# A change to a kernel

A Trainium2 kernel in raw Bass. Each change is traced through the code before it is run; then its result is given, and at the end why.

## The inputs

From the reference program:

~~~python
D_MODEL = 1024
BATCH = 1
SEQ = 1024
DEPTH = 1
CHUNK = 128
A_WIDTH = D_MODEL
A_GROUPS = 8
A_GROUP_DIM = A_WIDTH // A_GROUPS
N_HEADS = 16
HEAD_DIM = 64
B_WIDTH = N_HEADS * HEAD_DIM
DILATED_PATTERNS = ((128, 1), (512, 4), (2048, 16))
BLOCK = 128
N_BRANCHES = 2
EPS = 1e-6
NEG_INF = -1e30
IN_COLS = 3 * A_WIDTH + 4 * B_WIDTH + N_BRANCHES * D_MODEL
DEPTH_2 = 2
N_A = DEPTH_2 // 2
N_B = DEPTH_2 - N_A
EXPAND = 2
D_INNER = EXPAND * D_MODEL
SSM_HEAD_DIM = 64
SSM_HEADS = D_INNER // SSM_HEAD_DIM
N_GROUPS = 4
HEADS_PER_GROUP = SSM_HEADS // N_GROUPS
D_STATE = 128
CONV_K = 4
CONV_DIM = D_INNER + 2 * N_GROUPS * D_STATE
IN_PROJ_DIM = 2 * D_INNER + 2 * N_GROUPS * D_STATE + SSM_HEADS
DT_MIN = 0.001
DT_MAX = 0.1
SB_HEAD_DIM = 64
SB_HEADS = D_MODEL // SB_HEAD_DIM
SB_WIDTH = SB_HEADS * SB_HEAD_DIM
SB_BLOCK = 128
PLE_DIM = 256
NORM_EPS = 1e-6
_drawn_inputs = setup_inputs
def setup_inputs(seed=0):
    out = dict(first_inputs(seed))
    for name, value in second_inputs(seed + 1).items():
        if name != "x":
            out[name + "_2"] = value
    return out
def setup_inputs(seed=0):
    import zlib
    import numpy as np
    out = dict(_drawn_inputs(seed))
    spreads = {}
    factors = {'g_v': 6.271,
     'm_conv_b_2': 5.911,
     'kv_norm_2': 4.08,
     'k_norm_2': 8.0,
     's_norm_2': 4.242,
     'q_norm_2': 8.0,
     'ple_norm_2': 5.928}
    for name, (base, spread) in spreads.items():
        noise = np.random.default_rng([zlib.crc32(name.encode()), seed]).standard_normal(out[name].shape)
        drawn = base * np.exp(spread * noise) if base else spread * noise
        out[name] = __import__('jax').numpy.asarray(drawn.astype(out[name].dtype))
    for name, factor in factors.items():
        out[name] = (out[name] * factor).astype(out[name].dtype)
    return out
~~~

## The kernel

This version passes the check below. Parts that the changes do not touch are left out, as marked.

~~~python
from contextlib import ExitStack
import numpy as np
import concourse.bass as bass
from concourse import mybir
F32 = mybir.dt.float32
F32R = mybir.dt.float32r
ALU = mybir.AluOpType
ACT = mybir.ActivationFunctionType
P = 128
S = 1024
DM = 1024
KT = DM // P
NC = S // P
H = 512
EPS = 1e-6
HEADS = 16
HD = 64
PAIRS = HEADS // 2
NEG = -1e30
GROUPS = 4
GT = 4
# ... lines 22 to 38 left out
class Kernel:
    def __init__(self, nc, ctx, io):
        self.nc, self.io = nc, io
        self.taken = []
        def sb(name, shape, dt=F32):
            return ctx.enter_context(nc.sbuf_tensor(name, shape, dt))
        self.ones = sb("ones", [P, P])
        self.ident = sb("ident", [P, P])
# ... lines 47 to 54 left out
        self.whi = sb("whi", [P, 2, 8, P], F32R)
        self.wlo = sb("wlo", [P, 2, 8, P], F32R)
        self.w_land = [ctx.enter_context(nc.semaphore(f"w_land{s}")) for s in range(2)]
        self.w_hi = ctx.enter_context(nc.semaphore("w_hi"))
        self.w_lo = ctx.enter_context(nc.semaphore("w_lo"))
    def semaphores(self, prefix):
        def sem(name):
            self.taken.append(self.nc.alloc_semaphore(prefix + name))
# ... lines 63 to 68 left out
    def gain(self, name, k):
        return self.vec[:, VEC[name] + k:VEC[name] + k + 1]
# ... lines 71 to 76 left out
        n0, count = FIRST[stage], STAGES[stage]
# ... lines 78 to 82 left out
    def split_hi(self, act, lap, s):
        act.wait_ge(self.w_land[s], 16 * lap + 16)
        act.activation(self.whi[:, s, :, :], self.wraw[:, s, :, :], ACT.Copy).then_inc(self.w_hi, 1)
    def split_lo(self, dve, lap, s):
        dve.wait_ge(self.w_hi, 2 * lap + (s + 1))
        dve.tensor_tensor(self.wlo[:, s, :, :], self.wraw[:, s, :, :],
                          self.whi[:, s, :, :].bitcast(F32), ALU.subtract).then_inc(self.w_lo, 1)
    def products(self, pe, out, s, w0, k, xhi, xlo, half, start, stop):
        cols = slice(half * H, half * H + H)
        pe.matmul(out, self.whi[:, s, w0, :], xhi[:, k, cols], start=start, stop=False)
        pe.matmul(out, self.whi[:, s, w0, :], xlo[:, k, cols], start=False, stop=False)
        return pe.matmul(out, self.wlo[:, s, w0, :], xhi[:, k, cols], start=False, stop=stop)
    def dense(self, pe, out, s, xhi, xlo, x_ready=None):
        for k in range(KT):
            if x_ready is not None:
                pe.wait_ge(x_ready, k + 1)
# ... lines 99 to 104 stand in the diff
            act.activation(xhi[:, k, :], src[:, k, :], ACT.Copy).then_inc(done, 1)
        else:
            act.activation(xhi[:, k, :], src[:, k, :], ACT.Copy, scale=self.gain(gain, k)).then_inc(done, 1)
    def tile_lo(self, dve, xlo, xhi, src, k, gain, hi_done, done):
        dve.wait_ge(hi_done, k + 1)
        high = xhi[:, k, :].bitcast(F32)
        if gain is None:
            dve.tensor_tensor(xlo[:, k, :], src[:, k, :], high, ALU.subtract).then_inc(done, 1)
        else:
            dve.scalar_tensor_tensor(xlo[:, k, :], src[:, k, :], self.gain(gain, k), high,
                                     ALU.mult, ALU.subtract).then_inc(done, 1)
# ... lines 116 to 165 left out
def stage_v(K, block, D, x_sb, xhi, xlo, vN):
    nc, n0 = K.nc, FIRST["v"]
    with ExitStack() as ctx:
        sem = K.semaphores("v_")
        turned = ctx.enter_context(nc.psum_tensor("v_turned", [P, S], F32))
        sums = ctx.enter_context(nc.psum_tensor("v_sums", [P, H], F32))
        scaled = ctx.enter_context(nc.sbuf_tensor("v_scaled", [P, 2, S], F32))
        x_hi, x_lo, sq_done, acc_done = sem("x_hi"), sem("x_lo"), sem("sq"), sem("acc")
        sums_done, root_done, rtok_done = sem("sums"), sem("root"), sem("rtok")
        spread_done, r_done = sem("spread"), sem("r")
        mm, evac, gelu, vsq, vacc = sem("mm"), sem("evac"), sem("gelu"), sem("vsq"), sem("vacc")
# ... lines 177 to 197 left out
        def _(pe):
            pe.wait_ge(const_land, 48)
            def input_tile(s, k):
                pe.wait_ge(x_lo, k + 1)
# ... lines 202 to 232 left out
            def tile(n, s):
                pe.wait_ge(K.w_lo, n + (n0 + 1))
                pe.wait_ge(evac, n - 1)
                K.dense(pe, D[:, s, :], s, xhi, xlo).then_inc(mm, 1)
# ... lines 237 to 329 left out
def stage_ug(K, block, before, D, xhi, xlo, vN, yhi, ylo):
    nc, io, n0 = K.nc, K.io, FIRST["ug"]
    ends, steps = before
    with ExitStack() as ctx:
# ... lines 334 to 341 left out
        mm, u_scaled, g_scaled, u_gelu, g_silu = sem("mm"), sem("us"), sem("gs"), sem("gelu"), sem("silu")
        ws_land, bs_land, select_go = sem("ws_land"), sem("bs_land"), sem("select_go")
        wm_done, v_scaled, mix, biased, uy, y_done = sem("wm"), sem("vs"), sem("mix"), sem("biased"), sem("uy"), sem("y")
        y_hi, y_lo = sem("y_hi"), sem("y_lo")
# ... lines 346 to 441 left out
    nc, n0 = K.nc, FIRST["pa"]
# ... lines 443 to 445 left out
        mm, g_scaled, g_sig, m_done, spilled = sem("mm"), sem("gs"), sem("sig"), sem("merged"), sem("spilled")
# ... lines 447 to 502 left out
        return dict(mm=mm, g_scaled=g_scaled, spilled=spilled)
# ... lines 504 to 517 left out
def half_done_slot(c, half):
    return SLOT_OF[(2 * c + half) * KT + KT - 1]
def stage_attention(K, block, before, D, xhi, xlo, stack, out, y_first, gates):
    nc, io = K.nc, K.io
    name = "att"
    n0 = FIRST[name]
    TK, TQ, TV, TG = range(4)
    with ExitStack() as ctx:
        sem = K.semaphores(name + "_")
        sb = lambda n, shape: ctx.enter_context(nc.sbuf_tensor(f"{name}_{n}", shape, F32))
# ... lines 528 to 547 left out
        dn, evac = sem("dn"), sem("evac")
# ... lines 549 to 586 left out
        def _(pool):
# ... lines 588 to 606 left out
            def split(p, c):
                K.split_lo(pool, 2 * p + (n0 // 2 + c // 2), c % 2)
# ... lines 609 to 637 left out
            pool.wait_ge(y_left, 16 * PAIRS)
        @block.tensor
        def _(pe):
            def units(p, a, b):
                for u in range(a, b):
# ... lines 643 to 649 left out
                    if k == KT - 1:
                        last.then_inc(dn, 1)
# ... lines 652 to 727 left out
        def _(act):
            def split(p, c):
                if not (isinstance(p, int) and p == 0 and c < 2):
                    act.wait_ge(dn, 8 * p + (2 * c - 2))
                K.split_hi(act, 2 * p + (n0 // 2 + c // 2), c % 2)
# ... lines 733 to 768 left out
            def pair(p, q, more):
                for slot in range(19):
# ... lines 771 to 780 left out
                    if slot == half_done_slot(0, 1) + 1:
                        split(p + 1, 2)
                    if slot == half_done_slot(1, 1) + 1:
                        split(p + 1, 3)
                    if more:
                        if slot == half_done_slot(TK, 1) + 1:
# ... lines 787 to 789 left out
                    if slot == half_done_slot(2, 1) + 1:
                        split(p + 2, 0)
# ... lines 792 to 796 left out
            split(0, 2)
            high(0, 0, TK)
            split(0, 3)
            high(0, 0, TQ)
            split(1, 0)
            for g in range(2):
# ... lines 803 to 808 stand in the diff
                cols = slice(half * H, half * H + H)
                dve.wait_ge(dn, 8 * p + (2 * c + half + 1))
                if c == TK and not (p == 0):
                    dve.wait_ge(k_lo, 2 * p)
# ... lines 813 to 815 left out
                if c == TQ and p < PAIRS:
# ... lines 817 to 820 left out
            def low_q(p, q, h):
                dve.wait_ge(q_hi, p + 1)
                rows_h = slice(HD * h, HD * h + HD)
                dve.tensor_tensor(stack[HD - HD * h:P - HD * h, q, h, :], qT[rows_h, :],
                                  stack[rows_h, q, h, :].bitcast(F32), ALU.subtract).then_inc(q_lo, 1)
# ... lines 826 to 843 left out
            def low_v(p, q, g):
# ... lines 845 to 848 left out
                dve.tensor_tensor(v1[:, q, 4 * g:4 * g + 4, 0:HD], v[:, :, HD:P],
                                  v1[:, q, 4 * g:4 * g + 4, HD:P].bitcast(F32), ALU.subtract).then_inc(v_lo, 1)
            def low_weights(p, u, g):
# ... lines 852 to 854 left out
                dve.tensor_tensor(w_low[:, n % 2, 0:cols], turned[n % 2][:, 0:cols],
                                  w_high[:, n % 2, 0:cols].bitcast(F32), ALU.subtract).then_inc(t_lo, 1)
# ... lines 857 to 895 left out
                if c == TQ:
                    for h in range(2):
                        low_q(0, 0, h)
            for g in range(2):
# ... lines 900 to 905 stand in the diff
    HALF = KT // 2
    with ExitStack() as ctx:
        sem = K.semaphores("pb_")
        D2, D3, D4 = (ctx.enter_context(nc.psum_tensor(f"pb_D{i}", [P, S], F32)) for i in (2, 3, 4))
        late = [t[:, :] for t in (D, D2, D3, D4)]
# ... lines 911 to 913 left out
        y_hi, y_lo, y_land = sem("y_hi"), sem("y_lo"), [sem(f"y_land{k}") for k in range(HALF)]
        mm, g_scaled, g_sig, prod, m_done, a_land = sem("mm"), sem("gs"), sem("sig"), sem("prod"), sem("merged"), sem("a_land")
# ... lines 916 to 933 left out
        def _(pe):
            def gate_tile(i):
                if i == 0:
                    pe.sem_inc(mm, 1)
                else:
                    pe.wait_ge(K.w_lo, 2 * i + (n0 + 1))
                    pe.wait_ge(g_scaled, i)
                    K.dense(pe, D[:, :], 0, xhi, xlo).then_inc(mm, 1)
            def early_tile(i):
# ... lines 943 to 949 stand in the diff
                    pe.wait_ge(g_scaled, HALF)
                if i == HALF + 1:
                    pe.wait_ge(prod, HALF)
                K.dense(pe, late[i - HALF], i % 2, yhi, ylo).then_inc(mm, 1)
# ... lines 954 to 959 left out
        def _(act):
            def early_tile(i):
                act.wait_ge(g_scaled, i + 1)
                act.activation(gate, gate, ACT.Sigmoid).then_inc(g_sig, 1)
                for s in range(2):
                    act.wait_ge(mm, 2 * i + s + 1)
                    K.split_hi(act, i + (n0 // 2 + 1), s)
            def late_tile(i):
                act.wait_ge(g_land[i % 2], 16 * ((i - HALF) // 2) + 16)
                act.activation(loaded_gate[i % 2], loaded_gate[i % 2], ACT.Sigmoid).then_inc(g_sig, 1)
                act.wait_ge(mm, HALF + i + 1)
                K.split_hi(act, n0 // 2 + HALF + (i - HALF) // 2 + 1, i % 2)
                for n in MERGED_PARTS[i]:
# ... lines 973 to 979 stand in the diff
                K.tile_hi(act, yhi, y, k, None, y_hi)
            for i in range(HALF):
                early_tile(i)
            for i in range(HALF, KT):
                late_tile(i)
        @block.vector
        def _(dve):
# ... lines 987 to 992 left out
            def early_tile(i):
# ... lines 994 to 996 left out
                K.split_lo(dve, i + (n0 // 2 + 1), 0)
                dve.wait_ge(mm, 2 * i + 2)
                merge_tile(i, gate, D2[:, :])
                K.split_lo(dve, i + (n0 // 2 + 1), 1)
            def late_tile(i):
                dve.wait_ge(mm, HALF + i + 1)
                merge_tile(i, loaded_gate[i % 2], late[i - HALF])
                K.split_lo(dve, n0 // 2 + HALF + (i - HALF) // 2 + 1, i % 2)
                for n in MERGED_PARTS[i]:
                    dve.wait_ge(o_hi, n + 1)
                    k = (HALF + n) % KT
# ... lines 1008 to 1014 stand in the diff
                early_tile(i)
            for i in range(HALF, KT):
                late_tile(i)
        return dict(mm=mm, prod=prod, o_lo=o_lo)
SH = 32
GH = SH // GROUPS
# ... lines 1021 to 1027 left out
class Decay:
    def __init__(self, nc, ctx, parts):
        sb = lambda n, shape, dt=F32: ctx.enter_context(nc.sbuf_tensor("decay_" + n, shape, dt))
        self.hi, self.lo, self.gain = parts
        self.tri, self.head, self.expA = sb("tri", [P, P]), sb("head", [P, 2, SH]), sb("expA", [P, SH])
def stage_out(K, block, before, f_sb, xhi, xlo, x_dram, decay):
    nc, io, n0, name = K.nc, K.io, FIRST["out"], "out"
    with ExitStack() as ctx:
        sem = K.semaphores(name + "_")
        D = ctx.enter_context(nc.psum_tensor(name + "_D", [P, 2, S], F32))
        raw = ctx.enter_context(nc.sbuf_tensor("decay_raw", [P, KT, SH], F32))
        mm, added = sem("mm"), sem("added")
        order = [(KT // 2 + i) % KT for i in range(KT)]
        sq_done, acc_done, landed, w_done = sem("sq"), sem("acc"), sem("landed"), sem("w_done")
# ... lines 1042 to 1050 left out
        def _(sp):
            sp.wait_ge(before["mm"], 3 * KT // 2)
            sp.dma_start(raw[:, :, :], io["w_dt"][:, :, :]).then_inc(landed, 16)
            sp.dma_start(decay.head[:, :, :], io["dt_head"][:, :].partition_broadcast(P)).then_inc(landed, 16)
            sp.dma_start(decay.tri[:, :], io["causal"][:, :]).then_inc(landed, 16)
# ... lines 1056 to 1068 left out
        def _(pe):
            for n in range(KT):
# ... lines 1071 to 1082 left out
                elif n < KT - 1:
                    K.dense(pe, D[:, n % 2, :], n % 2, xhi, xlo).then_inc(mm, 1)
# ... lines 1085 to 1089 left out
        def _(act):
            act.wait_ge(landed, 48)
            act.activation(decay.hi[:, :, :], raw[:, :, :], ACT.Copy).then_inc(w_done, 1)
            act.activation(decay.expA[:, :], decay.head[:, 1, :], ACT.Exp)
            for n in range(KT - 1):
# ... lines 1095 to 1097 left out
                for i in range(2):
                    if n >= 2:
                        act.wait_ge(acc_done, 2 * n + i - 3)
                    act.activation(K.sq[:, i, :] if n else accs[i][:, :], f_sb[:, n, :], ACT.Square,
                                   scale=K.gain("g_final", n) if i else 1.0).then_inc(sq_done, 1)
# ... lines 1103 to 1111 left out
def stage_ssm(K, block, before, xhi, xlo, f_sb, decay, dt, dte, acum, e_acum, e_end, acum_dram):
    nc, io, n0 = K.nc, K.io, FIRST["ssm"]
    out_mm, out_added, out_acc, x_free, add_tile = before
    with ExitStack() as ctx:
        sem = K.semaphores("ssm_")
        sb = lambda n, shape, dt=F32: ctx.enter_context(nc.sbuf_tensor("ssm_" + n, shape, dt))
        D = ctx.enter_context(nc.psum_tensor("ssm_D", [P, S], F32))
# ... lines 1119 to 1131 left out
        yhi = sb("yhi", [P, GT, S], F32R)
# ... lines 1133 to 1141 left out
        ylo = sb("ylo", [P, GT, S], F32R)
# ... lines 1143 to 1149 left out
        dn, evac = sem("dn"), sem("evac")
# ... lines 1151 to 1156 left out
        silu, yz, y_hi, y_lo = sem("silu"), sem("yz"), sem("y_hi"), sem("y_lo")
# ... lines 1158 to 1161 left out
        x_hi, x_lo, dt_mm, copied, stored = sem("x_hi"), sem("x_lo"), sem("dt_mm"), sem("copied"), sem("stored")
# ... lines 1163 to 1202 left out
        def _(pe):
# ... lines 1204 to 1283 left out
            def group(g):
# ... lines 1285 to 1330 left out
                for o in (3, 2, 0, 1):
# ... lines 1332 to 1335 left out
                    for k in range(GT - 1):
                        if o == 3:
                            pe.wait_ge(y_lo, 4 * g + (k + 1))
# ... lines 1339 to 1341 left out
                pe.wait_ge(y_lo, 4 * g + 4)
                for o in range(4):
                    out_products(o, GT - 1).then_inc(dn, 1)
                K.norm_spread(pe, pY, rtok_done, g + 1, spread_done)
                pe.wait_ge(st_done, STEPS * g + STEPS)
                for o in range(4, 2 * KT):
# ... lines 1348 to 1353 left out
                    last.then_inc(dn, 1)
# ... lines 1355 to 1357 left out
        def _(act):
            def split(g, m, outs):
                act.wait_ge(dn, OUTS * g + outs)
                K.split_hi(act, 7 * g + (n0 // 2 + m // 2), m % 2)
            def start():
                for k in range(KT):
# ... lines 1364 to 1369 left out
                    act.activation(xhi[:, k, :], f_sb[:, k, :], ACT.Copy, scale=decay.gain[:, k:k + 1]).then_inc(x_hi, 1)
                for i in range(2):
                    act.wait_ge(out_acc, 2 * (KT - 2) - 1 + i)
                    act.activation(K.sq[:, i, :], f_sb[:, KT - 1, :], ACT.Square,
                                   scale=K.gain("g_final", KT - 1) if i else 1.0).then_inc(sq_base, 1)
# ... lines 1375 to 1399 left out
            def group(g):
# ... lines 1401 to 1438 left out
                def high_y(k, cols):
                    act.sem_inc(high_go, 1)
                    return act.activation(yhi[:, k, cols], xs[:, k, cols], ACT.Copy,
# ... lines 1442 to 1446 left out
                for k in range(GT - 1):
                    act.wait_ge(yz_early, 3 * g + (k + 1))
                    high_y(k, slice(0, Y_EARLY)).then_inc(y_hi_early, 1)
                for k in range(GT - 1):
                    act.wait_ge(yz, 4 * g + (k + 1))
                    high_y(k, slice(Y_EARLY, S)).then_inc(y_hi, 1)
# ... lines 1453 to 1455 left out
                act.wait_ge(yz, 4 * g + GT)
                high_y(GT - 1, slice(0, S)).then_inc(y_hi, 1)
                square_y(2)
                square_y(GT - 1)
# ... lines 1460 to 1466 stand in the diff
            for g in range(GROUPS):
                group(g)
        @block.vector
        def _(dve):
            def split(g, m):
                K.split_lo(dve, 7 * g + (n0 // 2 + m // 2), m % 2)
            def scale(g, o, dst, half):
                cols = slice(half * H, half * H + H)
                dve.wait_ge(dn, OUTS * g + (o + 1))
# ... lines 1476 to 1481 left out
            def start():
                for k in range(KT):
                    if k == KT - 1:
                        add_tile(dve, k)
                    dve.wait_ge(x_hi, k + 1)
                    dve.scalar_tensor_tensor(xlo[:, k, :], f_sb[:, k, :], decay.gain[:, k:k + 1],
                                             xhi[:, k, :].bitcast(F32), ALU.mult, ALU.subtract).then_inc(x_lo, 1)
# ... lines 1489 to 1583 left out
            def group(g):
# ... lines 1585 to 1611 left out
                for slot in range(10):
# ... lines 1613 to 1623 left out
                    if slot == 7:
                        dve.wait_ge(y_turned, 8 * g + 7)
                        for k in range(GT - 1):
                            gate_y(k, slice(0, Y_EARLY)).then_inc(yz_early, 1)
# ... lines 1628 to 1638 left out
                for k in range(GT - 1):
                    dve.wait_ge(y_hi, 4 * g + (k + 1))
                    low_y(k, late).then_inc(y_lo, 1)
# ... lines 1642 to 1644 left out
                gate_y(GT - 1, slice(0, S)).then_inc(yz, 1)
                split(g, 11)
                dve.wait_ge(y_hi, 4 * g + GT)
                low_y(GT - 1, slice(0, S)).then_inc(y_lo, 1)
# ... lines 1649 to 1660 left out
                for j in range(KT):
                    for half in range(2):
                        cols = slice(half * H, half * H + H)
                        dve.wait_ge(dn, OUTS * g + (20 + 2 * j + half + 1))
                        dve.tensor_tensor(tmp[:, cols], banks[2 * j + half], Rg[:, cols],
# ... lines 1666 to 1672 stand in the diff
            for q in (xd, y_done, y_turned):
                dve.sem_inc(q, 1)
            start()
            for g in range(GROUPS):
                group(g)
        @block.gpsimd
        def _(pool):
            def group(g):
                for c in range(STEPS):
# ... lines 1682 to 1686 left out
                    for b in ([0, 1] if c == 0 else [c + 1] if c + 1 < NC else []):
                        pool.wait_ge(row_land[b % 2], 64 * g + (16 * (b // 2) + 16))
                        pool.sem_inc(select_go, 1)
                        pool.affine_select(out=E[b % 2], in_=E[b % 2], compare_op=ALU.is_ge, fill=NEG, base=0,
# ... lines 1691 to 1696 stand in the diff
                q_parts=16, q_square=16, q_sum=17)
def stage_embed(K, block, xhi, xlo, f_sb, unused):
    nc, io, name = K.nc, K.io, "ple0"
    n0 = FIRST[name]
    KP = 2
    with ExitStack() as ctx:
        sem = K.semaphores(name + "_")
        sb = lambda n, shape, dt=F32: ctx.enter_context(nc.sbuf_tensor(f"{name}_{n}", shape, dt))
        D = ctx.enter_context(nc.psum_tensor(name + "_D", [P, 2, S], F32))
        pP = ctx.enter_context(nc.psum_tensor(name + "_pP", [P, 2, S], F32))
        p_raw, p_hi, p_lo = unused[:, 0:KP, :], sb("p_hi", [P, KP, S], F32R), sb("p_lo", [P, KP, S], F32R)
        w_raw = unused[:, KP:2 * KP, :].rearrange("p a (b m) -> p (a b) m", m=P)
        w_raw = w_raw.rearrange("p (j k) m -> p j k m", k=KP)
        w_hi, w_lo = sb("w_hi", [P, KT, KP, P], F32R), sb("w_lo", [P, KT, KP, P], F32R)
# ... lines 1711 to 1713 left out
        landed, parts, p_lows = sem("landed"), sem("parts"), sem("p_lows")
        mm, pm, scaled, sig, gated, added = sem("mm"), sem("pm"), sem("scaled"), sem("sig"), sem("gated"), sem("added")
        x_hi, x_lo, sq_done, acc_done = sem("x_hi"), sem("x_lo"), sem("sq"), sem("acc")
# ... lines 1717 to 1746 left out
        def _(sp):
            sp.dma_start(p_raw[:, :, :], io["pT"][0].rearrange("(k p) t -> p k t", p=P)).then_inc(landed, 16)
            sp.dma_start(w_raw[:, :, :, :], io["w_ple"][0].rearrange("j p k m -> p j k m")).then_inc(landed, 16)
            K.load_ahead(sp, name)
        @block.tensor
        def _(pe):
            def embed(j):
                s = j % 2
                if j >= 2:
                    pe.wait_ge(gated, j - 1)
                for k in range(KP):
                    for half in range(2):
                        cols = slice(half * H, half * H + H)
                        pe.matmul(pP[:, s, cols], w_hi[:, j, k, :], p_hi[:, k, cols], start=k == 0, stop=False)
                        pe.matmul(pP[:, s, cols], w_hi[:, j, k, :], p_lo[:, k, cols], start=False, stop=False)
                        last = pe.matmul(pP[:, s, cols], w_lo[:, j, k, :], p_hi[:, k, cols],
                                         start=False, stop=k == KP - 1)
                last.then_inc(pm, 1)
            for j in range(KT):
                s = j % 2
                if j == KT - 1:
                    embed(j)
# ... lines 1769 to 1784 stand in the diff
                    last = K.products(pe, D[:, 1, half * H:half * H + H], 1, k, k, xhi, xlo, half, k == 0, k == KT - 1)
                last.then_inc(x_free if k < KT - 1 else mm, 1)
        @block.scalar
# ... lines 1788 to 1802 stand in the diff
        @block.gpsimd
        def _(pool):
            for n in range(1, KT - 2):
                sum_square(pool, n)
        @block.vector
# ... lines 1808 to 1823 stand in the diff
        steps = dict(sigmoid=sigmoid, square=square, sum_square=sum_square, scale=scale, weigh=weigh)
        return ends, steps
def stage_stick(K, block, before, xhi, xlo, f_sb, f_dram, stack, out, embed):
    nc, io = K.nc, K.io
    name = "stick"
    ends, steps = before
    n0 = FIRST[name]
    TK, TV, TQ, TG = range(4)
    with ExitStack() as ctx:
        sem = K.semaphores(name + "_")
        sb = lambda n, shape: ctx.enter_context(nc.sbuf_tensor(f"{name}_{n}", shape, F32))
        ps = lambda n, cols: ctx.enter_context(nc.psum_tensor(f"{name}_{n}", [P, cols], F32))
        D = ps("D", S)
# ... lines 1837 to 1850 left out
        keep = sb("keep", [P, 2, S + 1])
# ... lines 1852 to 1855 left out
        gains = sb("gains", [P, 1])
        select = sb("select", [P, 2])
        first = sb("first", [P, S])
        kT = K.sq[:, 0, :]
        kRaw, square, kN = K.sq[:, 0, :], K.sq[:, 1, :], K.sq[:, 1, :]
        dn, evac = sem("dn"), sem("evac")
# ... lines 1862 to 1866 left out
        landed, masks, w_gain, recip = sem("landed"), sem("masks"), sem("w_gain"), sem("recip")
        turn, t_hi, t_lo, pv = sem("turn"), sem("t_hi"), sem("t_lo"), sem("pv")
        y_part, y_add, y_out, silu, gated = sem("y_part"), sem("y_add"), sem("y_out"), sem("silu"), sem("gated")
        x_hi, x_lo, sums_done, root_done = sem("x_hi"), sem("x_lo"), sem("sums"), sem("root")
# ... lines 1871 to 1881 left out
        def _(sp):
            sp.wait_ge(ends["added"], KT)
            sp.dma_start(select[:, :], io["select"][:, :]).then_inc(landed, 16)
# ... lines 1885 to 1895 left out
            sp.wait_ge(qk, 16 * (PAIRS - 1))
# ... lines 1897 to 1903 left out
            for j in range(KT):
                sp.wait_ge(e_copy, 2 * j + 2)
                sp.dma_start(embed[j, :, :], K.sq[:, j % 2, :]).then_inc(e_left[j % 2], 16)
                if j == KT - 3:
                    sp.wait_ge(qk, 16 * PAIRS)
# ... lines 1909 to 1913 left out
        def output_parts(act, k):
            if k < KT - 1:
                act.wait_ge(y_land[k], 16)
            else:
                act.wait_ge(y_out, PAIRS)
            if k == KT // 2:
                act.wait_ge(e_mm, 2 * KT)
            src = f_sb[:, k, :] if k < KT - 1 else y_sb[:, :]
            act.activation(xhi[:, k, :], src, ACT.Copy).then_inc(o_hi, 1)
        def output_low_parts(dve, k):
            src = f_sb[:, k, :] if k < KT - 1 else y_sb[:, :]
            dve.wait_ge(o_hi, k + 1)
            dve.tensor_tensor(xlo[:, k, :], src, xhi[:, k, :].bitcast(F32), ALU.subtract).then_inc(o_lo, 1)
        @block.tensor
        def _(pe):
            def units(p, a, b):
                for u in range(a, b):
# ... lines 1931 to 1937 left out
                    if k == KT - 1:
                        last.then_inc(dn, 1)
            def first_units(half, k0, k1):
                for k in range(k0, k1):
                    pe.wait_ge(x_lo, k + 1)
                    last = K.products(pe, D[:, half * H:half * H + H], 0, k, k, xhi, xlo, half, k == 0, k == KT - 1)
                if k1 == KT:
                    last.then_inc(dn, 1)
# ... lines 1946 to 2023 left out
            def embed_half(n):
                j, half = n // 2, n % 2
                if n == 0:
                    pe.wait_ge(e_low, 2)
                    pe.wait_ge(evac, 8 * PAIRS + 2)
# ... lines 2029 to 2072 left out
            pe.wait_ge(masks, 4)
# ... lines 2074 to 2077 left out
        def _(act):
            def split(p, c):
                if not (isinstance(p, int) and p == 0 and c < 2):
                    act.wait_ge(dn, 8 * p + (2 * c - 2))
                if not (isinstance(p, int) and p == PAIRS):
                    act.wait_ge(w_gain, 4 * p + (c + 1))
                K.split_hi(act, 2 * p + (n0 // 2 + c // 2), c % 2)
# ... lines 2085 to 2163 left out
            def ahead(p, q, slot):
                if slot == half_done_slot(0, 1) + 1:
                    split(p, 2)
                if slot == half_done_slot(1, 1) + 1:
                    split(p, 3)
                if slot == AUX_SLOT["q_sum"]:
                    square_of(p, q, 1)
                    split(p + 1, 0)
                aux(p, q, slot)
            def pair(p, q, more):
                for slot in range(19):
# ... lines 2175 to 2180 left out
                    if slot == 1:
                        gate(p, q)
                        split(p + 1, 1)
                    if not more:
                        if slot in (2, 3):
                            act.wait_ge(e_land, 32)
                            act.wait_ge(dn, 8 * PAIRS)
# ... lines 2188 to 2200 stand in the diff
                        output_parts(act, k)
            act.sem_inc(sig, 1)
            act.wait_ge(ends["mm"], KT - 1)
            split(0, 0)
            for k in range(KT - 1):
                act.wait_ge(ends["x_free"], k + 1)
                K.tile_hi(act, xhi, f_sb, k, None, x_hi)
            steps["sigmoid"](act, KT - 1)
            act.wait_ge(ends["mm"], KT)
            split(0, 1)
            steps["square"](act, KT - 1)
            K.tile_hi(act, xhi, f_sb, KT - 1, None, x_hi)
            K.norm_root(act, pV, DM, sums_done, root_done)
            act.wait_ge(masks, 4)
# ... lines 2215 to 2217 left out
            for p in range(PAIRS):
                pair(p, p % 2, p < PAIRS - 1)
        @block.vector
        def _(dve):
            def split(p, c):
                K.split_lo(dve, 2 * p + (n0 // 2 + c // 2), c % 2)
            def scale(p, q, c, half):
                cols = slice(half * H, half * H + H)
                dve.wait_ge(dn, 8 * p + (2 * c + half + 1))
# ... lines 2227 to 2233 left out
            def products(p, r):
# ... lines 2235 to 2238 left out
                dve.tensor_tensor_scan(k, k, first[:, S - n:S][:, ::-1], 0.0, ALU.mult, ALU.max).then_inc(scan, 1)
            def low_v(p, q, g):
# ... lines 2241 to 2244 left out
                dve.tensor_tensor(v1[:, q, 4 * g:4 * g + 4, 0:HD], v[:, :, HD:P],
                                  v1[:, q, 4 * g:4 * g + 4, HD:P].bitcast(F32), ALU.subtract).then_inc(v_lo, 1)
            def low_weights(p, u, g):
# ... lines 2248 to 2250 left out
                dve.tensor_tensor(w_low[:, n % 2, 0:cols], turned[n % 2][:, 0:cols],
                                  w_high[:, n % 2, 0:cols].bitcast(F32), ALU.subtract).then_inc(t_lo, 1)
# ... lines 2253 to 2264 left out
            def norm_k(p, g):
                dve.wait_ge(k_spread, 2 * p + (g + 1))
                k = kRaw[:, g * H:g * H + H]
                dve.scalar_tensor_tensor(k, k, gains[:, 0:1], pV[:, :], ALU.mult, ALU.mult).then_inc(k_done, 1)
# ... lines 2269 to 2274 left out
            def low_q(p, q, h):
                dve.wait_ge(q_hi, p + 1)
                rows_h = slice(HD * h, HD * h + HD)
                dve.tensor_tensor(stack[HD - HD * h:P - HD * h, q, h, :], qT[rows_h, :],
                                  stack[rows_h, q, h, :].bitcast(F32), ALU.subtract).then_inc(q_lo, 1)
# ... lines 2280 to 2293 left out
            def ahead(p, q, slot):
# ... lines 2295 to 2298 left out
                if slot == 2 and p > 0:
                    split(p, 1)
                if slot == half_done_slot(0, 1) + 1:
                    split(p, 2)
                if slot == half_done_slot(1, 1) + 1:
                    split(p, 3)
                aux(p, q, slot)
            def pair(p, q, more):
                for slot in range(19):
# ... lines 2308 to 2313 left out
                    if not more and slot == 2:
                        split(p + 1, 1)
                    if not more and slot in (3, 4):
                        dve.wait_ge(e_high, slot - 2)
                        dve.tensor_tensor(e_lo[slot - 3], e_raw[slot - 3], e_hi[slot - 3].bitcast(F32),
# ... lines 2319 to 2329 stand in the diff
                        output_low_parts(dve, k)
            dve.sem_inc(evac, 2)
            dve.sem_inc(t_lo, 2)
            dve.sem_inc(y_add, 1)
            split(0, 0)
            for k in range(KT - 2):
                K.tile_lo(dve, xlo, xhi, f_sb, k, None, x_hi, x_lo)
            steps["scale"](dve, KT - 1)
            K.tile_lo(dve, xlo, xhi, f_sb, KT - 2, None, x_hi, x_lo)
            steps["weigh"](dve, KT - 1)
            split(0, 1)
            steps["sum_square"](dve, KT - 1)
# ... lines 2342 to 2354 stand in the diff
        @block.gpsimd
        def _(pool):
            def gain(p, c):
                n = (p + (n0 // 4)) * 2 + c // 2
                pool.wait_ge(K.w_land[c % 2], 16 * n + 16)
                g = K.vec[:, VEC["kv_norm"]:VEC["kv_norm"] + KT] if c in (TK, TV) else \
                    K.vec[:, VEC["s_norm"]:VEC["s_norm"] + KT]
                tile = K.wraw[:, c % 2, :, :]
                pool.tensor_tensor(tile, tile, g.unsqueeze(2).to_broadcast([P, KT, P]), ALU.mult).then_inc(w_gain, 1)
            def weigh(p, r):
# ... lines 2365 to 2369 left out
                pool.tensor_tensor(row, row,
                                   keep[:, r % 2, S - n + 1:S + 1], ALU.mult).then_inc(ex, 1)
# ... lines 2372 to 2377 left out
            def low_k(p, q):
# ... lines 2379 to 2381 left out
                for h in range(2):
                    rows_h = slice(HD * h, HD * h + HD)
                    pool.tensor_tensor(k_low[rows_h, h, :], kT[rows_h, :],
                                       stack[rows_h, q, 2 + h, :].bitcast(F32), ALU.subtract).then_inc(k_lo, 1)
# ... lines 2386 to 2423 left out
            pool.wait_ge(masks, 4)
# ... lines 2425 to 2449 left out
def stage_sout(K, block, before, xhi, xlo, h, f_dram):
    nc, n0 = K.nc, FIRST["sout"]
    with ExitStack() as ctx:
        sem = K.semaphores("sout_")
        D = ctx.enter_context(nc.psum_tensor("sout_D", [P, 2, S], F32))
        mm, added, sq_done, acc_done, x_free = sem("mm"), sem("added"), sem("sq"), sem("acc"), sem("x_free")
# ... lines 2456 to 2483 left out
        def _(pe):
            pe.wait_ge(before["e_copy"], 2 * KT)
            for n in range(KT):
                pe.wait_ge(K.w_lo, n0 + n + 1)
                if n == 1:
                    pe.wait_ge(before["sig"], 16 * PAIRS + 1)
                if n >= 2:
                    pe.wait_ge(added, n - 1)
                if n < KT - 1:
                    K.dense(pe, D[:, n % 2, :], n % 2, xhi, xlo, before["o_lo"] if n == 0 else None).then_inc(mm, 1)
# ... lines 2494 to 2515 left out
def stage_last(K, block, before, xhi, xlo, h, product, embed, out):
    nc, io, name = K.nc, K.io, "ple1"
    n0 = FIRST[name]
    ends, steps = before
    with ExitStack() as ctx:
        sem = K.semaphores(name + "_")
        D = ctx.enter_context(nc.psum_tensor(name + "_D", [P, 2, S], F32))
        spread = ctx.enter_context(nc.psum_tensor(name + "_spread", [P, S], F32))
        sums = ctx.enter_context(nc.psum_tensor(name + "_sums", [P, H], F32))
        gate = K.sq
        mm, scaled, sig, gated, added = sem("mm"), sem("scaled"), sem("sig"), sem("gated"), sem("added")
        x_hi, x_lo, sums_done, root_done = sem("x_hi"), sem("x_lo"), sem("sums"), sem("root")
# ... lines 2528 to 2531 left out
        def _(sp):
            for q in ends["e_left"]:
                sp.wait_ge(q, 16 * (KT // 2))
            for j in range(KT):
                sp.dma_start(product[:, j, :], embed[j, :, :]).then_inc(e_land[j], 16)
# ... lines 2537 to 2601 left out
def bass_program(nc, io, out):
    with ExitStack() as ctx:
        K = Kernel(nc, ctx, io)
        def tensors(stack, *names, dt=F32):
            return [stack.enter_context(nc.sbuf_tensor(n, [P, KT, S], dt)) for n in names]
# ... lines 2607 to 2609 left out
        embed = nc.dram_tensor("embed", (KT, P, S), F32, kind="Internal").ap()
# ... lines 2611 to 2614 left out
        with ExitStack() as b1:
# ... lines 2616 to 2618 left out
            with ExitStack() as b2:
# ... lines 2620 to 2622 left out
                with nc.Block() as block:
                    with nc.psum_tensor("a_D", [P, 2, S], F32) as D:
# ... lines 2625 to 2627 left out
                        with ExitStack() as b3:
                            yhi, ylo = tensors(b3, "ya_hi", "ya_lo", dt=F32R)
# ... lines 2630 to 2634 left out
                with nc.Block() as block, ExitStack() as b3:
                    with bank, ExitStack() as b4:
                        yhi, ylo = tensors(b4, "yb_hi", "yb_lo", dt=F32R)
                        before = stage_pb(K, block, D, xhi, xlo, y_dram, y, yhi, ylo, branch_a, gates, y)
                    with ExitStack() as shared:
                        parts = [shared.enter_context(nc.sbuf_tensor("decay_" + n, [P, KT, SH], F32R)) for n in ("hi", "lo")]
                        parts.append(shared.enter_context(nc.sbuf_tensor("decay_gain", [P, KT], F32)))
# ... lines 2642 to 2648 left out
                with nc.Block() as block:
                    with nc.sbuf_tensor("ple_in", [P, 4, S], F32) as unused:
# ... lines 2651 to 2693 left out
    put("q_g", np.tile(a["q_norm_2"][0], 2))
    put("k_g", np.tile(a["k_norm_2"], 2))
# ... lines 2696 to 2714 left out
~~~

## The check

Each version is built for the chip and then run in the instruction-level simulator with its race detector on. The run must end, and the outputs must be finite and agree with the reference within bounds. A version can fail by a data race, a semaphore race, a deadlock, NaN or inf, wrong values, a read of memory that it has not written, or a refusal by the build. The simulator fills memory that was never written with NaN and refuses most reads of bytes that still belong to an earlier tile.

## Change 1, to the kernel above

~~~diff
--- before.py
+++ after.py
@@ -99,6 +99,18 @@
             for half in range(2):
                 last = self.products(pe, out[:, half * H:half * H + H], s, k, k, xhi, xlo, half,
                                      k == 0, k == KT - 1)
+        return last
+    def dense_by_parts(self, pe, out, s, xhi, xlo, hi_ready, lo_ready):
+        for k in range(KT):
+            pe.wait_ge(hi_ready, k + 1)
+            for half in range(2):
+                cols = slice(half * H, half * H + H)
+                pe.matmul(out[:, cols], self.whi[:, s, k, :], xhi[:, k, cols], start=k == 0, stop=False)
+                pe.matmul(out[:, cols], self.wlo[:, s, k, :], xhi[:, k, cols], start=False, stop=False)
+            pe.wait_ge(lo_ready, k + 1)
+            for half in range(2):
+                cols = slice(half * H, half * H + H)
+                last = pe.matmul(out[:, cols], self.whi[:, s, k, :], xlo[:, k, cols], start=False, stop=k == KT - 1)
         return last
     def tile_hi(self, act, xhi, src, k, gain, done):
         if gain is None:
@@ -803,6 +815,7 @@
                 high_v(0, 0, g)
             for p in range(PAIRS):
                 pair(p, p % 2, p < PAIRS - 1)
+            split(PAIRS + 1, 1)
         @block.vector
         def _(dve):
             def scale(p, q, c, half):
@@ -900,6 +913,8 @@
                 low_v(0, 0, g)
             for p in range(PAIRS):
                 pair(p, p % 2, p < PAIRS - 1)
+            dve.wait_ge(dn, 8 * (PAIRS + 1) + 1)
+            K.split_lo(dve, 2 * (PAIRS + 1) + n0 // 2, 1)
 MERGED_PARTS = {4: (0, 1, 2), 5: (3, 4), 6: (5,), 7: (6, 7)}
 def stage_pb(K, block, D, xhi, xlo, y_dram, y, yhi, ylo, spill, gates, merged):
     nc, n0 = K.nc, FIRST["pb"] + 4
@@ -943,7 +958,10 @@
                 pe.wait_ge(K.w_lo, 2 * i + (n0 + 2))
                 if i >= 1:
                     pe.wait_ge(prod, i)
-                K.dense(pe, D2[:, :], 1, yhi, ylo, y_lo if i == 0 else None).then_inc(mm, 1)
+                if i == 0:
+                    K.dense_by_parts(pe, D2[:, :], 1, yhi, ylo, y_hi, y_lo).then_inc(mm, 1)
+                else:
+                    K.dense(pe, D2[:, :], 1, yhi, ylo).then_inc(mm, 1)
             def late_tile(i):
                 pe.wait_ge(K.w_lo, n0 + HALF + i + 1)
                 if i == HALF:
@@ -973,7 +991,6 @@
                     act.wait_ge(m_done, n + 2)
                     k = (HALF + n) % KT
                     act.activation(xhi[:, k, :], merged[:, k, :], ACT.Copy).then_inc(o_hi, 1)
-            K.split_hi(act, n0 // 2, 1)
             for k in range(KT):
                 if k >= HALF:
                     act.wait_ge(y_land[k - HALF], 16)
@@ -1008,7 +1025,6 @@
                     dve.tensor_tensor(xlo[:, k, :], merged[:, k, :], xhi[:, k, :].bitcast(F32),
                                       ALU.subtract).then_inc(o_lo, 1)
             dve.sem_inc(m_done, 1)
-            K.split_lo(dve, n0 // 2, 1)
             for k in range(KT):
                 K.tile_lo(dve, ylo, yhi, y, k, None, y_hi, y_lo)
             for i in range(HALF):
@@ -1460,7 +1476,7 @@
                 act.wait_ge(sums_done, g + 1)
                 act.activation(K.root[:, :], pCB[:, 0:NC], ACT.Sqrt, scale=1.0 / GC,
                                bias=K.eps[:, 0:1]).then_inc(root_done, 1)
-                for m in range(4):
+                for m in range(4 if g < GROUPS - 1 else 3):
                     split(g, 12 + m, 24 + 4 * m)
             act.sem_inc(cb_copy, 1)
             start()
@@ -1666,7 +1682,7 @@
                                           ALU.mult).then_inc(evac, 1)
                         dve.wait_ge(evac, OUTS * g + (20 + 2 * j + half + 3))
                         dve.tensor_tensor(f_sb[:, j, cols], f_sb[:, j, cols], tmp[:, cols], ALU.add).then_inc(scaled, 1)
-                    if j % 2 == 1:
+                    if j % 2 == 1 and not (g == GROUPS - 1 and j == KT - 1):
                         split(g, 12 + j // 2)
                     dve.wait_ge(scaled, 16 * g + (2 * j + 2))
             dve.sem_inc(evac, 2)
@@ -1691,6 +1707,7 @@
                                            pattern=[[0, GH], [1, P]], channel_multiplier=-1).then_inc(sel, 1)
             for g in range(GROUPS):
                 group(g)
+PARTS_SLOT = 11
 EMBED_HALVES = {4: (0,), 5: (1,), 6: (2,), 7: (3,), 8: (4,), 9: (5,), 10: (6,), 11: (7,), 12: (8,), 13: (9,),
             14: (10,), 15: (11,), 16: (12,), 17: (13,), 18: (14, 15)}
 AUX_SLOT = dict(k_square=5, k_sum=6, k_wide=8, k_spread0=9, k_spread1=10, v_turn0=12, v_turn1=13, k_parts=11, k_low=17,
@@ -1769,16 +1786,18 @@
                 pe.wait_ge(K.w_lo, n0 + j + 1)
                 if j >= 2:
                     pe.wait_ge(scaled, j - 1)
-                if j < KT - 1:
-                    K.dense(pe, D[:, s, :], s, xhi, xlo, x_lo if j == 0 else None).then_inc(mm, 1)
                 if j == 0:
-                    pe.wait_ge(p_lows, 2)
+                    K.dense_by_parts(pe, D[:, s, :], s, xhi, xlo, x_hi, x_lo).then_inc(mm, 1)
+                elif j < KT - 1:
+                    K.dense(pe, D[:, s, :], s, xhi, xlo).then_inc(mm, 1)
                 if j == 1:
                     pe.wait_ge(acc_done, KT)
                     K.norm_sums(pe, sums, sums_done)
+                    pe.wait_ge(p_lows, 2)
+                    embed(0)
                     K.norm_spread(pe, spread, rtok_done, 1, spread_done)
                     pe.wait_ge(r_done, 1)
-                if j < KT - 1:
+                if 0 < j < KT - 1:
                     embed(j)
             for k in range(KT):
                 for half in range(2):
@@ -1788,15 +1807,18 @@
         def _(act):
             for k in range(KT):
                 K.tile_hi(act, xhi, f_sb, k, name, x_hi)
+            K.split_hi(act, n0 // 2, 1)
             act.wait_ge(landed, 32)
             act.activation(p_hi[:, :, :], p_raw[:, :, :], ACT.Copy).then_inc(parts, 1)
             act.activation(w_hi[:, :, :, :], w_raw[:, :, :, :], ACT.Copy).then_inc(parts, 1)
             for k in range(KT):
                 K.square(act, f_sb[:, k, :], k, sq_done, acc_done)
+            act.wait_ge(mm, 1)
+            K.split_hi(act, n0 // 2 + 1, 0)
             K.norm_root(act, sums, DM, sums_done, root_done)
             for n in range(KT - 1):
                 sigmoid(act, n)
-                if n < KT - 2:
+                if 0 < n < KT - 2:
                     act.wait_ge(mm, n + 1)
                     K.split_hi(act, n // 2 + (n0 // 2 + 1), n % 2)
                 square(act, n)
@@ -1808,16 +1830,19 @@
         def _(dve):
             for k in range(KT):
                 K.tile_lo(dve, xlo, xhi, f_sb, k, name, x_hi, x_lo)
+            K.split_lo(dve, n0 // 2, 1)
+            dve.wait_ge(parts, 1)
+            dve.tensor_tensor(p_lo[:, :, :], p_raw[:, :, :], p_hi[:, :, :].bitcast(F32), ALU.subtract).then_inc(p_lows, 1)
             dve.wait_ge(parts, 2)
-            dve.tensor_tensor(p_lo[:, :, :], p_raw[:, :, :], p_hi[:, :, :].bitcast(F32), ALU.subtract).then_inc(p_lows, 1)
             dve.tensor_tensor(w_lo[:, :, :, :], w_raw[:, :, :, :], w_hi[:, :, :, :].bitcast(F32),
                               ALU.subtract).then_inc(p_lows, 1)
             K.sum_squares(dve, KT, sq_done, acc_done)
+            K.split_lo(dve, n0 // 2 + 1, 0)
             K.norm_recip(dve, root_done, rtok_done)
             K.norm_copy(dve, spread, spread_done, r_done)
             for n in range(KT - 1):
                 scale(dve, n)
-                if n < KT - 2:
+                if 0 < n < KT - 2:
                     K.split_lo(dve, n // 2 + (n0 // 2 + 1), n % 2)
                 weigh(dve, n)
         ends = dict(mm=mm, pm=pm, scaled=scaled, gated=gated, added=added, acc=new_acc, x_free=x_free)
@@ -2188,13 +2213,13 @@
                             act.activation(e_hi[slot - 2], e_raw[slot - 2], ACT.Copy).then_inc(e_high, 1)
                         for n in EMBED_HALVES.get(slot - 1, ()):
                             embed_copy(n)
+                        if PARTS_SLOT <= slot < PARTS_SLOT + KT // 2:
+                            output_parts(act, slot - PARTS_SLOT)
                     if more:
                         ahead(p + 1, 1 - q, slot)
                 if not more:
                     for n in EMBED_HALVES[18]:
                         embed_copy(n)
-                    for k in range(KT // 2):
-                        output_parts(act, k)
                 part_y(p, 7)
                 if not more:
                     for k in range(KT // 2, KT):
@@ -2319,11 +2344,10 @@
                                           ALU.subtract).then_inc(e_low, 1)
                     if more:
                         ahead(p + 1, 1 - q, slot)
+                    elif PARTS_SLOT < slot <= PARTS_SLOT + KT // 2:
+                        output_low_parts(dve, slot - PARTS_SLOT - 1)
                 if more:
                     scale(p + 1, 1 - q, 3, 1)
-                else:
-                    for k in range(KT // 2):
-                        output_low_parts(dve, k)
                 add_y(p, 7)
                 if not more:
                     for k in range(KT // 2, KT):
@@ -2342,13 +2366,14 @@
             K.tile_lo(dve, xlo, xhi, f_sb, KT - 1, None, x_hi, x_lo)
             K.norm_recip(dve, root_done, rtok_done)
             K.norm_copy(dve, scores, spread_done, r_done)
-            dve.wait_ge(landed, 16)
-            dve.memset(first[:, 0:S - P], 0.0).then_inc(masks, 1)
-            dve.tensor_copy(first[:, S - P:S], K.ident[:, :]).then_inc(masks, 1)
-            dve.memset(keep[:, :, S:S + 1], 0.0).then_inc(masks, 1)
-            dve.tensor_tensor(gains[:, :], K.gain("q_g", 0), K.gain("k_g", 0), ALU.mult).then_inc(masks, 1)
             for slot in range(19):
                 ahead(0, 0, slot)
+                if slot == half_done_slot(0, 0) + 1:
+                    dve.wait_ge(landed, 16)
+                    dve.memset(first[:, 0:S - P], 0.0).then_inc(masks, 1)
+                    dve.tensor_copy(first[:, S - P:S], K.ident[:, :]).then_inc(masks, 1)
+                    dve.memset(keep[:, :, S:S + 1], 0.0).then_inc(masks, 1)
+                    dve.tensor_tensor(gains[:, :], K.gain("q_g", 0), K.gain("k_g", 0), ALU.mult).then_inc(masks, 1)
             scale(0, 0, 3, 1)
             for p in range(PAIRS):
                 pair(p, p % 2, p < PAIRS - 1)
~~~

### Trace

1. Hunks, in order.
 - `dense_by_parts` is new: whi·xhi and wlo·xhi after `hi_ready`, whi·xlo after `lo_ready`.
 - Attention ACT adds `split(PAIRS + 1, 1)`; attention DVE adds a wait for dn 73 and `split_lo` slot 1.
 - pb: early tile 0 uses the new function with y_hi, y_lo; its slot-1 splits go.
 - ssm: the last group drops split 15 on ACT and DVE.
 - `PARTS_SLOT = 11` is new.
 - ple0: tile 0 goes by parts, embed(0) moves to j == 1, slot-1 splits enter, and the split of tile 2 moves up.
 - stick: output parts 0..3 move to slots 11..14 (ACT) and 12..15 (DVE); the masks block moves into the ahead loop.

2. `dense_by_parts`. Each half is one 512-column fp32 bank. At k=0 each bank gets `start=True` once, on its first product; the other five products of k=0 have False. At k=7 each bank's last product has stop. In a middle trip, k=3, the waits are 4 and 4. The three products per k are those of `products`, in another order. `first_mm` clears one 2 KiB bank, as the Trainium skill's PSUM page says, so the second half's start cannot harm the first half. `last` is the final matmul and matmuls complete in order, so mm covers everything.

3. Attention split index. `split(9, 1)` on ACT waits dn 8·9+0 = 72 and uses lap 18 + n0//2, slot 1: local tile 37. In pb `n0 = FIRST["pb"] + 4`, and the removed call was `K.split_hi(act, n0 // 2, 1)`. Attention already runs `split(p + 2, 0)` at p=7, tile 36, and pb's `gate_tile(0)` only does `pe.sem_inc(mm, 1)`. So tile 36 is multiplied in attention, pb's n0 is attention's plus 36, and the laps agree.

4. Can dn reach 73? Tiles 0..35 give 72 increments; tile 36 adds one per half through `last.then_inc(dn, 1)`. The calling lines are left out, but pb's skipped gate tile needs that product. Tile 36 needs w_hi and w_lo of slot 0, whose splits come before the new ones. No cycle appears.

5. Is w_lo raced? In attention Pool increments it (`K.split_lo(pool, ...)`), and now DVE does too. Pool's increment for tile 36 is needed before tile 36's first half, which gives dn 73, and DVE waits for exactly 73. The increments are therefore ordered. Overwriting whi slot 1 waits for tile 35 (dn 72); wlo slot 1 is written after w_hi and dn 73. This closes by `dve.wait_ge(dn, 8 * (PAIRS + 1) + 1)`. Whether tile 37's load is issued inside attention depends on left-out load lines.

6. pb. Early tile 0 waits w_lo n0+2, now met before the block. yhi tile k is read after y_hi k+1, ylo after y_lo k+1; ACT and DVE fill them in that order. ACT's split for i=0, s=1 waits mm 2, the end of this tile. Slot 1 is safe.

7. ssm drop. `split(3, 15)` had lap 21+7 = 28 plus n0//2, slot 1, dn offset 36. It returns as `K.split_hi(act, n0 // 2, 1)` and its low twin in ple0. DVE's skip at j = 7, g = 3 is 12+3 = 15, the same tile. ple0 takes no `before` and stands in a later Block, so ssm's readers of slot 1 have ended. w_hi and w_lo counts continue: one earlier tile by ssm, then this one.

8. ple0 counts. DVE increments w_lo to n0+2, then n0+3 for tile 2, then loop trips n=1..5 give tiles 3..7: eight tiles in all. ACT splits tile 2 after mm 1, so whi slot 0 is free; wlo follows through w_hi. PE at j=2 waits n0+3, and `scaled` 1 as before.

9. ple0 cycle check. PE tile 0 needs x_hi and x_lo only. PE tile 1 needs w_lo n0+2: DVE after x_lo, ACT after x_hi. DVE then needs parts 1 and 2 from ACT, which need landed 32. The squares run between ACT and DVE; ACT then waits mm 1, already fed. DVE's tile-2 low split needs that ACT split. PE runs norm_sums, p_lows 2, embed(0), norm_spread; p_lows is raised before the sums on DVE. ACT's root needs only sums_done. Nothing circles.

10. Does embed(0) hurt sums or spread? D and pP take 4 banks each, all eight, so both views share them. In the old order embed(0) was written before norm_sums and read later, so neither sums nor spread may lie in pP slot 0. embed(0) still writes slot 0 only; embed(1) stays behind r_done. pm order is 0, 1, 2 as before.

11. Stick output parts. Overwriting xhi[:, 0:4] needs the dense readers finished: ACT waits `dn, 8 * PAIRS` in slots 2 and 3. Do the embed operands lie there? `if k == KT // 2: act.wait_ge(e_mm, 2 * KT)` guards only k ≥ 4, which places them in the upper half. DVE's slot 12 waits o_hi 1, issued in ACT's slot 11; the last, slot 15, waits o_hi 4 from slot 14. xlo is ordered behind dn 64 through o_hi.

12. Could ACT hang on y_land[0] at slot 11? SP's loop waits e_copy 2j+2, and at j=5 that is 12, the copy of half 11, done at ACT slot 16. If y_land[0..3] were loaded behind it, a cycle would form. A group after `qk, 16 * (PAIRS - 1)` stands before the loop, but its lines are left out; so are those at 1909. The guard at k = 4 fits the lower half being loaded early. This remains the main open point.

13. Masks move. ACT, PE and Pool wait masks 4; DVE now first runs ahead slots up to `half_done_slot(0, 0) + 1`. What can those need? A scale of the first half needs dn 1, which `first_units` can give from x_lo alone; its calls are left out. DVE's `split(0, 2)`, which needs ACT past masks, comes only at `half_done_slot(0, 1) + 1`, eight units later. With 64 units over 19 slots that is a later slot. Aux work starts at slot 5.

14. Early scale writes K.sq slot 0 before `landed`. The slot's earlier use ended before sums_done, and DVE has passed norm_recip and norm_copy, which follow from it. `first`, `keep` and `gains` keep `landed, 16` in front and the masks wait behind; `norm_k` also needs k_spread from PE, which comes after ACT's wait for masks 4.

15. Weighing. Every printed count agrees and no printed cycle or unguarded overwrite was found. The riskiest new access is DVE's split of tile 37 beside Pool's w_lo increments, closed by the dn 73 wait. The remaining risk is a hang through unseen SP loads or `first_units` placement. The forecast is a pass.

Verdict before the run: it passes the check (chance of passing: 77 in 100).

### Result

The version passed the check. It also gave the right result on a Trainium2 chip.

## Why change 1 passed

A near version failed with a semaphore race:

~~~text
SemaphoreRace: DVE (I-9126) increments semaphore 103:w_lo from 77 to 78 and is not ordered after PE (I-6153)'s wait for it >= 77, which can be met by Pool (I-1876) (incremented it to 77) and also by this update: on hardware the wait may pass after either.
~~~

From that version to this one:

~~~diff
--- before.py
+++ after.py
@@ -914,4 +914,5 @@
             for p in range(PAIRS):
                 pair(p, p % 2, p < PAIRS - 1)
+            dve.wait_ge(dn, 8 * (PAIRS + 1) + 1)
             K.split_lo(dve, 2 * (PAIRS + 1) + n0 // 2, 1)
 MERGED_PARTS = {4: (0, 1, 2), 5: (3, 4), 6: (5,), 7: (6, 7)}
~~~

The delicate place is the hand-over of `w_lo` from Pool to DVE at the end of attention. Pool's `K.split_lo(pool, ...)` raises it for attention's tiles; the change moves tile 37's low split from pb into attention on DVE, where the two engines overlap.

Of PE's progress, `split(PAIRS + 1, 1)` on ACT waits only for dn 72, the end of tile 35. In the near version DVE's `split_lo` then waited for `w_hi` alone. Nothing made it follow PE's wait for tile 36. The message shows exactly this: PE waits for 77, Pool raises it to 77, DVE raises it from 77 to 78 unordered after that wait. With attention's n0 = 40, 77 is n0 + 37 (tile 36) and 78 is n0 + 38 (tile 37). If DVE counted first, PE could likely start tile 36 before Pool's low part landed (not run on a chip).

`dve.wait_ge(dn, 8 * (PAIRS + 1) + 1)` waits for 73. Tile 36's first half gives that count, after PE has passed its wait. The old `K.split_lo(dve, n0 // 2, 1)` stood in pb's later block.

The deciding rule is in the message: an increment must be ordered after any wait that it could otherwise satisfy in another's place, or after the increments that the wait counts.

The trace in hindsight. The forecast was right. Step 5 decided it: Pool's count for tile 36 comes before dn 73, and DVE waits for 73. The near version's message confirms that reason.

Step 2 is false in "the other five products of k=0 have False": k=0 has six products over both halves, two with `start=True`, so four have False.

Steps 4, 12 and 13 rested on left-out lines: the calls for tile 36, SP's loads of the output parts, and the `first_units` calls with the slot table. Steps 3, 10 and 11 partly inferred tile numbering and memory placement from neighbouring waits. The pass settles in the simulator the doubts about a hang in steps 12 and 13 and about tile 37's load in step 5; the chip run gave the right result too.

To carry over. When a tile's preparation moves into a stage where another engine increments the same counting semaphore, check that the new increment is ordered after the consumer's wait for the preceding count or after the increments which that wait counts, not merely after its own data is ready.
